# A change to a kernel

A Trainium2 kernel in Tile. Each change is traced through the code before it is run; then its result is given, and at the end why.

## The inputs

From the reference program:

~~~python
D_MODEL = 1024
BATCH = 1
SEQ = 2048
DEPTH = 1
DEC_BATCH = 1
DEC_SEQ = 512
PAST_LEN = 128
D_MIX = D_MODEL
D_RWKV = D_MIX // 2
D_ATTN = D_MIX - D_RWKV
RWKV_HEAD = 64
N_RWKV_HEADS = D_RWKV // RWKV_HEAD
ATTN_HEAD = 64
N_ATTN_HEADS = D_ATTN // ATTN_HEAD
DECAY_LORA = 64
ICLR_LORA = 64
RWKV_COLS = 4 * D_RWKV + DECAY_LORA + ICLR_LORA
ATTN_COLS = 4 * D_ATTN
D_IN = RWKV_COLS + ATTN_COLS
N_DIR = 2
GRID_W = 64
NA_ROWS = 8
NA_COLS = 16
RMS_EPS = 1e-6
LNX_EPS = 64e-5
kernel_name = 'hybrid_rwkv7_natten2d_encoder'
_first_inputs = setup_inputs
_narrow_inputs = setup_inputs
~~~

The reference program's inputs, by name, type and shape:

~~~text
x_prompt: float32 [1, 2048, 1024]
x_sample: float32 [1, 512, 1024]
norm_g: float32 [1, 1024]
w_in: float32 [1, 1024, 4224]
shift_mu: float32 [1, 2176]
w0: float32 [1, 2, 512]
w_up: float32 [1, 2, 64, 512]
a0: float32 [1, 2, 512]
a_up: float32 [1, 2, 64, 512]
k_k: float32 [1, 512]
k_a: float32 [1, 512]
r_k: float32 [1, 8, 64]
lnx_g: float32 [1, 512]
lnx_b: float32 [1, 512]
q_norm_g: float32 [1, 64]
k_norm_g: float32 [1, 64]
rpb: float32 [1, 8, 15, 31]
w_out: float32 [1, 1024, 1024]
~~~

## The kernel

This version passes the check below. Parts that the changes do not touch are left out, as marked.

~~~python
import collections
import numpy as np
import concourse.bass as bass
import concourse.bass_isa as bass_isa
import concourse.tile as tile
from concourse import mybir
F32 = mybir.dt.float32
F32R = mybir.dt.float32r
F16 = mybir.dt.float16
BF16 = mybir.dt.bfloat16
I32 = mybir.dt.int32
AF = mybir.ActivationFunctionType
ALU = mybir.AluOpType
AX = mybir.AxisListType
PSUM = bass.MemoryType.PSUM
DRAM = bass.MemoryType.DRAM
NTOK = 2560
NTILE = 20
HALF_C = 0.5 * float(np.exp(-0.5))
NEG = -1.0e30
IN_NAMES = [
    "x", "wr", "wa", "wo", "ng", "mu", "up", "w0", "a0", "kk", "ka", "rk", "lg", "lb", "gq", "gk",
    "b_top", "b_mid", "b_bot", "b_smp", "ident", "mask", "sgn", "smask", "blk",
]
def tile_order():
    t = np.arange(NTOK).reshape(5, 8, 4, 16).transpose(0, 2, 1, 3)
    return t.reshape(-1)
def score_masks():
    s = np.arange(64)[:, None]
    t = np.arange(64)[None, :]
    out = np.zeros((2, 128, 128), np.float32)
    for d in range(2):
        k, r = (63 - s, 63 - t) if d else (s, t)
        out[d, :64, :64] = s < t
        out[d, :64, 64:] = -1.0 * (s <= r)
        out[d, 64:, :64] = k < t
        out[d, 64:, 64:] = k <= r
    return np.ascontiguousarray(out.transpose(1, 0, 2))
# ... lines 39 to 44 left out
        per = []
# ... lines 46 to 60 left out
def layouts(inp):
# ... lines 62 to 74 left out
    res = {
# ... lines 76 to 82 left out
        "gq": np.tile(a["q_norm_g"], (128, 1)), "gk": np.tile(a["k_norm_g"], (128, 1)),
# ... lines 84 to 86 left out
        "smask": np.tile(np.concatenate([np.zeros(1), np.ones(64)]).astype(np.float32), (128, 8)),
# ... lines 88 to 91 left out
FULL_BELOW = 0.42
class Ref:
    def __init__(self, buf, steps, arr, dt):
        self.buf, self.steps, self.arr, self.dt = buf, steps, arr, dt
    @property
    def shape(self):
        return self.arr.shape
    def __getitem__(self, idx):
        return Ref(self.buf, self.steps + (lambda a: a[idx],), self.arr[idx], self.dt)
    def first_partition(self):
        return (self.arr.ctypes.data - self.buf.arr.ctypes.data) // self.buf.arr.strides[0]
    def run(self):
        n = self.arr.itemsize
        for size, stride in zip(self.arr.shape[::-1], self.arr.strides[::-1]):
            if stride != n:
                break
            n *= size
        return n
    def rearrange(self, pat, **sizes):
        return Ref(self.buf, self.steps + (lambda a: a.rearrange(pat, **sizes),), view_rearrange(self.arr, pat, sizes),
                   self.dt)
    def to_broadcast(self, shape):
        shape = list(shape)
        return Ref(self.buf, self.steps + (lambda a: a.to_broadcast(shape),), np.broadcast_to(self.arr, shape), self.dt)
    def bitcast(self, dt):
        return Ref(self.buf, self.steps + (lambda a: a.bitcast(dt),), self.arr, dt)
    def real(self):
        a = self.buf.real()[:]
        for f in self.steps:
            a = f(a)
        return a
# ... lines 123 to 150 left out
    def __init__(self, make, shape, dt, psum, prior):
        super().__init__(self, (), np.empty(shape, np.dtype("V%d" % mybir.dt.size(dt))), dt)
        self.make, self.psum, self.priors, self.tile = make, psum, prior, None
        self.wrote, self.read, self.before, self.closed = [], [], [], False
    def real(self):
        if self.tile is None:
            self.tile = self.make()
        return self.tile
class Plan:
    ENGINES = ("tensor", "vector", "scalar", "gpsimd", "sync")
    NOTICE = {"tensor": {"tensor": 0.0, "vector": 0.2, "scalar": 0.2, "gpsimd": 0.2, "sync": 0.19},
# ... lines 162 to 165 left out
    def __init__(self, tc):
        self.tc, self.ops, self.boost = tc, [], 0
        self.rings, self.turn, self.held = {}, collections.Counter(), []
        self.cuts, self.kinds, self.areas = [0], {}, {}
    def pool(self, bufs=1, **kw):
        return PlanPool(self, self.tc.alloc_tile_pool(bufs=bufs, **kw), kw.get("space") == PSUM, bufs)
    def lay(self, at, *rings):
        for tag, size, count in rings:
            self.rings.setdefault(tag, []).extend((at + i * size, at + (i + 1) * size) for i in range(count))
            at += count * size
        return at
    def tile(self, shape, dt, name, tag=None, rounded=None):
        ring = self.rings[tag or name]
        lo, hi = ring[self.turn[tag or name] % len(ring)]
        self.turn[tag or name] += 1
        size = int(np.prod(shape[1:])) * mybir.dt.size(dt)
        assert size <= hi - lo, (tag or name, shape)
        rounded = dt == F32R if rounded is None else rounded
        seg = max(c for c in self.cuts if c <= lo)
        top = min([c for c in self.cuts if c > lo] or [max(e for r in self.rings.values() for _, e in r)])
        assert hi <= top, (tag or name, lo, hi, top)
        old = [h for l, e, h in self.held if l < hi and e > lo]
        if self.kinds.setdefault(seg, [rounded, 0, []])[0] != rounded:
            self.kinds[seg] = [rounded, self.kinds[seg][1] + 1, [h for l, e, h in self.held if seg <= l < top]]
        old += [h for h in self.kinds[seg][2] if h not in old]
        turn = self.kinds[seg][1]
        def make():
            if not self.areas:
                self.area = self.tc.alloc_tile_pool(name="sbuf", bufs=1)
            if (seg, turn) not in self.areas:
                self.areas[seg, turn] = self.area.tile([128, (top - seg) // 4], F32, tag=f"s{seg}", name="sbuf", bufs=1)
            a = self.areas[seg, turn][0:shape[0], (lo - seg) // 4:(lo - seg + size) // 4]
            a = a if dt == F32 else a.bitcast(dt)
            if len(shape) == 2:
                return a
            names = "abcdef"[:len(shape) - 1]
            return a.rearrange(f"p ({' '.join(names)}) -> p {' '.join(names)}", **dict(zip(names, shape[1:])))
        b = Buf(make, shape, dt, False, old)
        rest = []
        for l, e, h in self.held:
            if l < hi and e > lo:
                rest += [(l, lo, h)] if l < lo else []
                rest += [(hi, e, h)] if e > hi else []
            else:
                rest.append((l, e, h))
        self.held = rest + [(lo, hi, b)]
        return b
    def release(self):
        if self.areas:
            self.area.release()
    def engine(self, name):
        return PlanEngine(self, name)
    def add(self, eng, call, args, kw):
        out = kw["out"] if "out" in kw else args[0]
        writes = [a for a in (out, kw.get("accum_out")) if isinstance(a, Ref)]
# ... lines 221 to 228 left out
        for refs, wr in ((reads, False), (writes, True)):
            for r in refs:
# ... lines 231 to 233 left out
                for prior in b.priors:
                    b.before = b.before + [q for q, _ in prior.wrote + prior.read]
                    prior.closed = True
                b.priors = ()
                if wr and b.psum:
                    op.deps.update(q for q in b.before if not q.done)
                    b.wrote, b.read = [(op, r.arr)], []
                elif wr:
                    op.deps.update(q for q in b.before if not q.done)
                    b.wrote = [u for u in b.wrote if not same(u[1], r.arr)] + [(op, r.arr)]
                    b.read = [u for u in b.read if not same(u[1], r.arr)]
                else:
                    b.read.append((op, r.arr))
        op.deps.discard(op)
        self.ops.append(op)
        return op
    @staticmethod
    def cost(eng, call, out, reads, kw):
        n = int(np.prod(out.shape[1:]))
        psum = any(r.buf.psum for r in reads)
        if eng == "tensor":
            if call == "transpose" or reads[0].dt != F32:
                return max(n * (2 if call == "transpose" and reads[0].dt == F32 else 1), 60) / 2400.0 + 0.0025
            return max(4 * n, 60) / 2400.0 + 0.005
        if eng == "sync":
            return 0.48
        pointers = sum(1 for r in reads if int(np.prod(r.shape[1:])) == 1)
        if eng == "scalar":
            return 0.053 + n * 0.00083 + (0.0 if psum else 0.042) + 0.093 * (pointers + ("accum_out" in kw))
        if eng == "gpsimd":
            if call == "partition_all_reduce":
                return 0.38
            if call == "memset":
                return 0.03 + n * 0.001
            if call != "tensor_tensor":
                return 0.12 + n * 0.0035
            thin = 0.00168 if any(r.arr.strides[-1] == 0 and r.shape[-1] > 32 for r in reads) else 0.00189 if out.dt == F16 else 0.00212
            return 0.14 + n * thin
        if call == "reciprocal":
            return 0.06 + n * 0.0065
        n = max([n] + [int(np.prod(r.shape[1:])) for r in reads])
        two = call not in ("tensor_copy", "tensor_scalar", "memset")
        return (0.068 + n * (0.00104 if two or psum else 0.00052) + (0.061 if n > 1 else 0) * pointers)
    def run(self):
        import heapq
        ops = self.ops
        for op in ops:
            op.left = 0
            for q in op.deps:
                if not q.done:
                    op.left += 1
                    q.users.append(op)
        clock = dict.fromkeys(self.ENGINES, 0.0)
        future = {e: [] for e in self.ENGINES}
        ready = {e: [] for e in self.ENGINES}
        ready["full"] = []
        array = ArrayClock()
        seen, issued = {}, 0
        dma, lanes = 0.0, collections.deque([0.0] * 7)
        def release(op):
            t = max([0.0] + [q.end + self.NOTICE[q.eng][op.eng] for q in op.deps if q.end is not None])
            heapq.heappush(future[op.eng], (t, op.prio, op.n, op))
        for op in ops:
            if op.left == 0:
                release(op)
        left = len(ops)
        order = []
        while left:
            best = None
            for e in self.ENGINES:
                while future[e] and future[e][0][0] <= clock[e]:
                    t, p, n, op = heapq.heappop(future[e])
                    heapq.heappush(ready["full" if e == "tensor" and op.full() else e], (p, n, op))
                some = ready[e] or e == "tensor" and ready["full"]
                start = clock[e] if some else future[e][0][0] if future[e] else None
                if start is not None and (best is None or start < best[0]):
                    best = (start, e)
            if best is None:
                raise RuntimeError("the plan's buffers wait for each other")
            start, e = best
            queue = ready[e]
            if e == "tensor" and ready["full"] and (not queue or ready["full"][0] < queue[0] or array.wants_full(start)):
                queue = ready["full"]
            if not queue:
                clock[e] = start
                continue
            op = heapq.heappop(queue)[2]
            op.start = start
            if e == "sync":
                op.lane = ("sync", issued % 8)
                issued += 1
                late = {q.lane if q.eng == "sync" else (q.eng,) for q in op.deps
                        if q.turn > seen.get(q.lane if q.eng == "sync" else (q.eng,), -1)}
                for q in op.deps:
                    key = q.lane if q.eng == "sync" else (q.eng,)
                    seen[key] = max(seen.get(key, -1), q.turn)
                op.cost = 0.48 + (0.17 if any(len(k) > 1 for k in late) else 0.0) + (0.04 if any(len(k) == 1 for k in late) else 0.0)
            op.turn = len(order)
            clock[e] = op.end = start + (array.run(start, op) if e == "tensor" else op.cost)
            if e == "sync":
                dma = max(dma, op.end + 0.65) + op.transfer()
                op.end = dma + 0.95
                lanes.append(op.end - 0.05)
                clock[e] = max(clock[e], lanes.popleft())
            op.done = True
            order.append(op)
            left -= 1
            for u in op.users:
                u.left -= 1
                if u.left == 0:
                    release(u)
        with self.tc.manual_schedule():
            for op in order:
                op.issue(self.tc.nc)
        for op in ops:
            op.end = None
            op.deps, op.users = (), []
        self.ops = []
        return max(clock.values())
class ArrayClock:
    WINDOW = 4096 / 1200.0
    OFFSETS = (0.0, -0.25, -0.5, -0.75)
    def __init__(self):
        self.clocks = [[False, o * self.WINDOW, 0.0] for o in self.OFFSETS]
        self.past = collections.deque()
    def advance(self, start):
        for c in self.clocks:
            while c[1] + self.WINDOW <= start:
                c[0] = c[2] / self.WINDOW >= (0.41 if c[0] else 0.77)
                c[1] += self.WINDOW
                c[2] = sum((max(0.0, min(e, c[1] + self.WINDOW) - max(s, c[1]))) * r for s, e, r in self.past)
        while self.past and self.past[0][1] <= start - 2 * self.WINDOW:
            self.past.popleft()
    def wants_full(self, start):
        self.advance(start)
        done = sum((e - max(s, start - self.WINDOW)) * r for s, e, r in self.past if e > start - self.WINDOW)
        return not all(c[0] for c in self.clocks) or done < FULL_BELOW * self.WINDOW
    def run(self, start, op):
        self.advance(start)
        if op.args[0].first_partition():
            return 0.055
        cost = op.cost * (2.0 - sum(c[0] for c in self.clocks) / len(self.clocks))
        rows = op.args[1].shape[0] / 128.0
        self.past.append((start, start + cost, rows))
        for c in self.clocks:
            c[2] += max(0.0, min(start + cost, c[1] + self.WINDOW) - start) * rows
        return cost
def same(a, b):
    return a.shape == b.shape and a.strides == b.strides and a.ctypes.data == b.ctypes.data
def overlap(a, b):
    try:
        return np.shares_memory(a, b, max_work=300)
    except np.exceptions.TooHardError:
        return True
class Op:
    __slots__ = ("gid", "n", "eng", "call", "args", "kw", "cost", "prio", "deps", "users", "left", "start", "end",
                 "done", "lane", "turn")
    def __init__(self, n, eng, call, args, kw, cost, prio):
        self.n, self.eng, self.call, self.args, self.kw, self.cost, self.prio = n, eng, call, args, kw, cost, prio
        self.deps, self.users, self.left, self.end, self.done = set(), [], 0, None, False
    def full(self):
        return self.args[1].shape[0] == 128 and not self.args[0].first_partition()
    def transfer(self):
        refs = [a for a in self.args if isinstance(a, Ref)]
        return refs[0].arr.nbytes / (1.8e5 if min(a.run() for a in refs) < 512 else 3.6e5) + \
            (0.17 if any(a.shape[0] == 64 for a in refs) else 0.0)
    def issue(self, nc):
        real = lambda a: a.real() if isinstance(a, Ref) else a
        getattr(getattr(nc, self.eng), self.call)(*[real(a) for a in self.args],
                                                  **{k: real(v) for k, v in self.kw.items()})
class PlanEngine:
    def __init__(self, plan, name):
        self.plan, self.name = plan, name
    def __getattr__(self, call):
        return lambda *args, **kw: self.plan.add(self.name, call, args, kw)
class PlanPool:
    def __init__(self, plan, pool, psum, bufs):
        self.plan, self.pool, self.psum, self.bufs, self.turns = plan, pool, psum, bufs, {}
    def tile(self, shape, dt, name, tag=None, bufs=None):
        tag, bufs = tag or name, bufs or self.bufs
        turn = self.turns.setdefault(tag, [])
        b = Buf(lambda: self.pool.tile(shape, dt, tag=tag, name=name, bufs=bufs), shape, dt, self.psum,
                turn[-bufs:][:1] if len(turn) >= bufs else ())
        turn.append(b)
        return b
    def release(self):
        self.pool.release()
AHEAD = {'chain': 5000, 'finish': -300, 'inverse': -254, 'prep': 300, 'feed': 300, 'out': -1277, 'block': -1500, 'later': -519, 'gate': -772}
def memory(plan):
    KB = 1024
    lay = plan.lay
    at = lay(0, ("idt", 512, 1), ("bkt", 512, 1), ("wsm", 288, 1), ("mut", 96, 1), ("hmu", 96, 1), ("omu", 96, 1),
             *[(t, 32, 1) for t in ("ngt", "ang", "kkt", "vsc", "w0t", "a0t", "kat", "rkt", "lgt", "lbt", "sgt", "oka")])
    at = lay(at, *[(t, 32, 2) for t in ("wpam", "wpgs", "wsam", "wsgs", "sums")], ("m", 32, 4))
    end = lay(at, *[(t, 32, 2) for t in ("ss", "rsrx", "rstx", "waam", "wags", "hs")], ("wam", 32, 3),
              *[(t, 32, 1) for t in ("gm", "g8", "rsrg", "rstg")], *[(t, 64, 2) for t in ("ssq", "rsrn", "rstn")])
    end = max(end, lay(at, ("rs", 128, 2), ("gt", 32, 6), ("junk", 32, 4),
                       *[(t, 32, 2) for t in ("mean", "var", "rsrf", "rstf")]))
    K = end
    X = K + 40 * KB
    A = X + 80 * KB
    lay(K, ("kT", 40 * KB, 1))
    lay(X, *[(f"x{i}{b}", 8 * KB, 1) for b in (4, 0, 1, 2, 3) for i in "hl"])
    ub = A + 70 * KB
    end = ub + 6 * 2080
    plan.cuts += [X, X + 8 * KB, X + 16 * KB, X + 24 * KB, A, A + 4 * KB, A + 8 * KB, A + 12 * KB, A + 16 * KB,
                  A + 50 * KB, A + 54 * KB, A + 58 * KB, ub, end]
    lay(A, ("xt", 4 * KB, 8), ("z", 4 * KB, 2), ("jk", 2 * KB, 1), ("w256", 8 * KB, 1), ("wah", 4 * KB, 2),
        ("zh", 4 * KB, 1), ("wal", 4 * KB, 2), ("w256", 8 * KB, 1), ("gz", KB, 3), ("gain", 256, 1), ("gkt", 256, 1),
        ("idh", 256, 1))
    lay(end, ("sq", KB, 2))
    lay(A, ("bt", 2 * KB, 4), ("qh", 2 * KB, 2), ("ql", 2 * KB, 2), ("bt", 2 * KB, 1), ("vh", KB, 5), ("vl", KB, 5),
        ("w128", 4 * KB, 1), ("pe", 2 * KB, 3), ("o", 2 * KB, 2), ("sg", 2 * KB, 1), ("ph", KB, 3), ("pl", KB, 3),
        ("wph", 2 * KB, 2), ("wpl", 2 * KB, 2), ("wsh", 2 * KB, 1), ("wsl", 2 * KB, 1), ("sm", 2 * KB, 4),
        ("ub", 2080, 6))
    lay(K, ("SC", 4 * KB, 7), ("AT", 2 * KB, 4), ("X", 4 * KB, 1))
    lay(A, ("lw0", 2 * KB, 1), ("lw1", 2 * KB, 1), ("uph0", KB, 1), ("upl0", KB, 1), ("uph1", KB, 1), ("upl1", KB, 1),
        ("rt", 2 * KB, 2), ("kt", 2 * KB, 2), ("smt", 2080, 1), ("s2", 2080, 1), ("Em", 2080, 1), ("E", 2080, 1),
        ("tha", 2 * KB, 1), ("AK", 2 * KB, 2), ("mkt", KB, 1), ("st", 512, 4), ("rkb", 512, 2),
        ("QR", 2 * KB, 5), ("bs", 2 * KB, 1), ("tmp", KB, 1), ("zs0", 512, 2), ("zs1", 512, 2))
    lay(A + 50 * KB, ("wrh", 2 * KB, 2), ("wrl", 2 * KB, 2), ("AT", 2 * KB, 1), ("QR", 2 * KB, 1))
    lay(end, ("fy", 2 * KB, 1))
    lay(X, ("xx", 4 * KB, 4), ("wrh", 2 * KB, 2), ("wrl", 2 * KB, 2), ("UV", 2 * KB, 6), ("yt", 2 * KB, 3),
        ("QR", 2 * KB, 6), ("AT", 2 * KB, 5), ("SC", 4 * KB, 3), ("rd", 4 * KB, 1))
    lay(A, ("wl", 2 * KB, 4), ("ml", 2 * KB, 4))
def encoder_layer(tc, x, wr, wa, wo, ng, mu, up, w0, a0, kk, ka, rk, lg, lb, gq, gk,
                  b_top, b_mid, b_bot, b_smp, ident, mask, sgn, smask, blk, y):
    plan = Plan(tc)
    T, V, S, G, D = (plan.engine(e) for e in Plan.ENGINES)
    biases = [b_top, b_mid, b_mid, b_bot, b_smp]
    dr = plan.pool(name="dr", bufs=1, space=DRAM)
    ps = plan.pool(name="ps", bufs=1, space=PSUM)
    banks = {"z": 2, "u": 2, "in": 1, "acc": 2, "inv": 1}
    def bank(tag, shape=(128, 512), dt=F32):
        return ps.tile(list(shape), dt, tag=tag, name="b_" + tag, bufs=banks[tag])
    turns = collections.Counter()
    def spare():
        turns["spare"] += 1
        return ("u", "u", "in")[turns["spare"] % 3]
    tile = plan.tile
    memory(plan)
    def const(src, shape, name):
        t = tile(shape, F32, name=name)
        D.dma_start(t, src)
        return t
    plan.boost = 10 ** 6
# ... lines 480 to 489 left out
    ang = tile([128, 8], F32, name="ang")
    V.scalar_tensor_tensor(out=ang, in0=ngt, scalar=-1.0, in1=ngt, op0=ALU.mult, op1=ALU.max)
    hmu = tile([128, 17], F32, name="hmu")
    omu = tile([128, 17], F32, name="omu")
    V.tensor_scalar(out=hmu, in0=mut, scalar1=0.5, scalar2=None, op0=ALU.mult)
    V.tensor_scalar(out=omu, in0=mut, scalar1=-1.0, scalar2=1.0, op0=ALU.mult, op1=ALU.add)
    def dram(shape, name, dt=F32):
        return dr.tile(shape, dt, name=name)
# ... lines 498 to 508 left out
    def rsqrt(v, n, tag):
        r = tile([128, n], F32, tag="rsr" + tag, name="rsq_r")
        t = tile([128, n], F32, tag="rst" + tag, name="rsq_t")
        V.tensor_scalar(out=r[:].bitcast(I32), in0=v[:].bitcast(I32), scalar1=1, scalar2=-1,
                        op0=ALU.logical_shift_right, op1=ALU.bitwise_xor)
        V.tensor_scalar(out=r[:].bitcast(I32), in0=r[:].bitcast(I32), scalar1=0x5F3759E0, scalar2=None, op0=ALU.add)
        for _ in range(3):
            V.scalar_tensor_tensor(out=t, in0=r, scalar=-0.5, in1=r, op0=ALU.mult, op1=ALU.mult)
            V.tensor_tensor(out=t, in0=t, in1=v, op=ALU.mult)
            V.scalar_tensor_tensor(out=r, in0=t, scalar=1.5, in1=r, op0=ALU.add, op1=ALU.mult)
        return r
    def natural(ap):
        return ap.rearrange("p (r t c) -> p t r c", t=4, c=16)
    def tiled(ap):
        return ap.rearrange("p (t r c) -> p t r c", t=4, c=16)
    def wprep(src, n, tag, m1=None, w=None):
        if w is None:
            w = tile([128, 8, n], F32, tag="w%d" % n, name="w_" + tag)
            D.dma_start(w, src)
        am = tile([128, 8], F32, tag=tag + "am", name="am")
        V.tensor_reduce(out=am, in_=w, op=ALU.max, axis=AX.X, apply_absolute_value=True)
        V.tensor_tensor(out=am, in0=am, in1=ang, op=ALU.mult)
        m1 = tile([128, 4], F32, tag=tag + "m", name="m1") if m1 is None else m1
        V.tensor_reduce(out=m1[:, 0:1], in_=am, op=ALU.max, axis=AX.X)
        G.partition_all_reduce(m1[:, 1:2], m1[:, 0:1], 128, bass_isa.ReduceOp.max)
        V.tensor_scalar(out=m1[:, 1:2], in0=m1[:, 1:2], scalar1=1e-20, scalar2=None, op0=ALU.max)
        V.reciprocal(m1[:, 2:3], m1[:, 1:2])
        gs = tile([128, 8], F32, tag=tag + "gs", name="gs")
        V.tensor_scalar(out=gs, in0=ngt, scalar1=m1[:, 2:3], scalar2=2.0 ** 14, op0=ALU.mult, op1=ALU.mult)
        V.tensor_scalar(out=m1[:, 3:4], in0=m1[:, 1:2], scalar1=2.0 ** -24, scalar2=None, op0=ALU.mult)
# ... lines 539 to 541 left out
        S.copy(out=hi, in_=w)
        G.tensor_tensor(out=lo, in0=w, in1=hi, op=ALU.subtract)
# ... lines 544 to 552 left out
    V.tensor_tensor(out=gain, in0=gain, in1=gkt, op=ALU.mult)
    gm = tile([128, 4], F32, name="gm")
    V.tensor_reduce(out=gm[:, 0:1], in_=gain, op=ALU.max, axis=AX.X, apply_absolute_value=True)
    V.tensor_scalar(out=gm[:, 1:2], in0=gm[:, 0:1], scalar1=2.0 ** 28, scalar2=None, op0=ALU.max)
    V.reciprocal(gm[:, 1:2], gm[:, 1:2])
    V.tensor_scalar(out=gm[:, 1:2], in0=gm[:, 1:2], scalar1=2.0 ** 25, scalar2=None, op0=ALU.mult)
    g8 = tile([128, 1], F32, name="g8")
    V.tensor_scalar(out=g8, in0=gm[:, 0:1], scalar1=2.0 ** -20, scalar2=2.0 ** 28, op0=ALU.max, op1=ALU.min)
    V.tensor_scalar(out=g8, in0=g8, scalar1=0.125, scalar2=None, op0=ALU.mult)
    gr = rsqrt(g8, 1, "g")
    V.tensor_tensor(out=gm[:, 2:3], in0=g8, in1=gr, op=ALU.mult)
    V.tensor_scalar(out=gain, in0=gain, scalar1=gm[:, 1:2], scalar2=gr, op0=ALU.mult, op1=ALU.mult)
    idh = tile([128, 128], F16, name="idh")
    S.copy(out=idh, in_=idt)
# ... lines 567 to 601 left out
    def attn_weights(gi, kind, e):
        hi, lo, m1 = wprep(wa[gi, e], 256, "wa", w=w_first if (gi, e) == (1, 0) else None)
        hs = None
        if kind == "v":
            V.tensor_scalar(out=vsc[:, e:e + 1], in0=m1[:, 1:2], scalar1=2.0 ** -20, scalar2=None, op0=ALU.mult)
        if kind == "g":
            hs = tile([128, 1], F32, tag="hs", name="hs")
            V.tensor_scalar(out=hs, in0=m1[:, 3:4], scalar1=0.5, scalar2=None, op0=ALU.mult)
        return kind, e, hi, lo, m1, hs
# ... lines 611 to 681 left out
    for g in groups[2:]:
        W = attn_weights(*g)
# ... lines 684 to 697 left out
    def rwkv_weights(gi):
        hi, lo, m1 = wprep(wr[gi], 128, "wp" if gi < 5 else "ws", wsm[:, gi])
        if gi >= 5:
            D.dma_start(wsd[gi][0], hi)
            D.dma_start(wsd[gi][1], lo)
        return hi, lo
    def rwkv_group(gi, hi, lo):
        return {"gi": gi, "p": (gi - 1) // 4, "part": "krvg"[(gi - 1) % 4] if gi else "l", "hi": hi, "lo": lo,
                "m1": wsm[:, gi]}
# ... lines 707 to 714 left out
        S.activation(out=natural(ub[:, 1:513]), in_=tiled(pa[:]), func=AF.Copy, scale=W["m1"][:, 3:4])
# ... lines 716 to 731 left out
        G.tensor_tensor(out=sm, in0=ub[:, 0:512], in1=ub[:, 2:514], op=ALU.add)
        z = temp([128, 512], "zz")
        S.activation(out=z, in_=ub[:, 1:513], func=AF.Copy, scale=omu[:, gi:gi + 1])
        V.scalar_tensor_tensor(out=z, in0=sm, scalar=hmu[:, gi:gi + 1], in1=z, op0=ALU.mult, op1=ALU.add)
# ... lines 736 to 768 left out
    BTN, PEN = 5, 3
# ... lines 770 to 773 left out
            def vblock(g):
                if g not in vb:
                    vb[g] = [tile([128, 512], F16, tag=n, name=n) for n in ("vh", "vl")]
                    for t, src in zip(vb[g], vad):
                        D.dma_start(t, src[g * 256:(g + 1) * 256].rearrange("(r c) e -> r c e", c=64)[:, w0c:w0c + 32])
                return vb[g]
# ... lines 780 to 790 left out
                sums = tile([128, 8], F32, tag="sums", name="sums")
# ... lines 792 to 839 left out
    for gi in range(5):
        W = rwkv_group(gi, *rwkv_weights(gi))
# ... lines 842 to 852 left out
    for _ in tasks:
# ... lines 854 to 857 left out
    rkt = const(rk, [128, 4], "rkt")
    lgt = const(lg, [128, 4], "lgt")
    lbt = const(lb, [128, 4], "lbt")
    mkt = const(mask, [128, 2, 128], "mkt")
    sgt = const(sgn, [128, 1], "sgt")
    smt = const(smask, [128, 520], "smt")
    for t in (w0t, a0t, kat, rkt, lgt, lbt):
        V.tensor_scalar(out=t, in0=t, scalar1=0.5, scalar2=None, op0=ALU.mult)
    oka = tile([128, 4], F32, name="oka")
    V.tensor_scalar(out=oka, in0=kat, scalar1=-1.0, scalar2=1.0, op0=ALU.mult, op1=ALU.add)
    s2 = tile([128, 8, 65], F32, name="s2")
    G.memset(s2[:, :, 0:1], 0.0)
    sts = [[], []]
    for d in range(2):
        for i in range(2):
            t = tile([128, 128], F32, tag="st", name=f"st{d}_{i}")
            G.memset(t, 0.0)
            sts[d].append(t)
    turn = [0, 0]
    bd = [[dram([2, 128, 512], f"bd{p}_{b}") for b in range(5)] for p in range(4)]
    yd = [[dram([128, 512], f"yd{p}_{b}") for b in range(5)] for p in range(4)]
    steps = []
    for p in range(4):
        steps.append((p, (4, 4)))
        for i in range(4):
            steps.append((p, (i, 3 - i)))
    lora, ydone, state, rkb = {}, set(), {}, {}
    chunks = lambda ap: ap.rearrange("p (c s) -> p c s", s=64)
    def prep(p, d, b, W=G, take="acc"):
        J = {"p": p, "d": d, "b": b, "first": b in ((0, 4), (3, 4))[d]}
        rt = tile([128, 8, 64], F32, tag="rt", name="rt")
        kt = tile([128, 8, 64], F32, tag="kt", name="kt")
        if (p, d) not in lora:
            u = tile([128, 2, 128], F32, tag="tha", name="upt")
            D.dma_start(u, up[:, p, d])
            uh, ul = (tile([128, 2, 128], F32R, tag=f"up{n}{d}", name="up" + n) for n in "hl")
# ... lines 894 to 896 left out
        uh, ul = lora[p, d]
        lw = [tile([128, 512], F32, tag=f"lw{i}", name="lw", rounded=True) for i in range(2)]
        for i in range(2):
            D.dma_start(lw[i], zl[b][i].rearrange("h l s -> (h l) s"))
# ... lines 901 to 904 left out
        pw = bank(take)
        T.matmul(pw, ul[0:64, 0], lw[0][0:64], start=True, stop=False)
        T.matmul(pw, uh[:, 0], lw[0], start=False, stop=True)
        S.activation(out=s2[:, :, 1:65], in_=chunks(pw[:]), func=AF.Tanh, scale=0.5, bias=w0t[:, i:i + 1])
        pb = bank(take)
        T.matmul(pb, ul[0:64, 1], lw[1][0:64], start=True, stop=False)
        T.matmul(pb, uh[:, 1], lw[1], start=False, stop=True)
        tha = tile([128, 8, 64], F32, tag="tha", name="tha")
        S.activation(out=tha, in_=chunks(pb[:]), func=AF.Tanh, scale=0.5, bias=a0t[:, i:i + 1])
        V.tensor_scalar(out=s2[:, :, 1:65], in0=s2[:, :, 1:65], scalar1=1.0, scalar2=None, op0=ALU.add)
        Em = tile([128, 8, 65], F32, tag="Em", name="Em")
        flat = Em[:].rearrange("p c s -> p (c s)")
        V.tensor_tensor_scan(flat, smt, s2[:].rearrange("p c s -> p (c s)"), 0.0, ALU.mult, ALU.add)
        E = tile([128, 8, 65], F32, tag="E", name="E")
        S.activation(out=E[:].rearrange("p c s -> p (c s)"), in_=flat, func=AF.Exp, scale=HALF_C)
        S.activation(out=flat, in_=flat, func=AF.Exp, scale=-HALF_C)
        J["g"] = gt = tile([128, 8], F32, tag="gt", name="gt")
        G.tensor_copy(gt, Em[:, :, 64])
        half = lambda shape, tag: tile([128, 4] + shape, F32, tag=tag, name=tag)
        kd = kt
        J["QR"], J["SC"], J["AT"] = {}, {}, {}
        AK = {}
        if d == 0:
# ... lines 928 to 930 left out
        halves = [(c // 4, slice(c, c + 4)) for c in ((0, 4), (4, 0))[d]]
        for i, cs in halves:
            QR, A = J["QR"][i], AK[i] = half([2, 64], "QR"), half([2, 64], "AK")
# ... lines 934 to 936 left out
        S.activation(out=tha, in_=tha, func=AF.Identity, scale=kat[:, p:p + 1], bias=oka[:, p:p + 1])
        W.tensor_tensor(out=kd, in0=kt, in1=tha, op=ALU.mult)
        for i, cs in halves:
            QR, A = J["QR"][i], AK[i]
# ... lines 941 to 946 left out
        both = lambda ap: ap.rearrange("p a s -> p (a s)")
        for i, cs in halves:
            QR, A = J["QR"][i], AK[i]
            SC = J["SC"][i] = half([2, 128], "SC")
# ... lines 951 to 958 left out
            AT = J["AT"][i] = half([128], "AT")
# ... lines 960 to 964 left out
    def inverse(jobs):
        p = jobs[0]["p"]
        ad = dr.tile([64, 1024], F32, tag="ad", name="ad", bufs=2)
# ... lines 968 to 974 left out
        X = tile([128, 32, 32], F32, tag="X", name="X")
# ... lines 976 to 979 left out
        for d, J in enumerate(jobs):
            D.dma_start(rm[32 * d:32 * d + 32], ssd[p][J["b"]][d].rearrange("c h (k t) -> (c h k) t", t=32))
        V.tensor_scalar(out=rm, in0=rm, scalar1=1e-24, scalar2=2.0, op0=ALU.max, op1=ALU.mult)
        V.reciprocal(rm, rm)
        V.tensor_copy(rs, rm)
        V.tensor_scalar(out=rm, in0=rm, scalar1=-1.0, scalar2=None, op0=ALU.mult)
        tmp = tile([64, 256], F32, tag="tmp", name="tmp")
        bc = lambda ap, n, m: ap.to_broadcast([64, n, m])
        V.tensor_tensor(out=X, in0=mt.rearrange("p s t -> p t s"), in1=bc(rm[:, :, None], 32, 32), op=ALU.mult)
        for i in range(1, 31):
            n = 31 - i
            prod = tmp[:, 0:n * i].rearrange("p (s t) -> p s t", t=i)
            V.tensor_tensor(out=prod, in0=bc(X[:, i + 1:32, i:i + 1], n, i),
                            in1=bc(X[:, i:i + 1, 0:i], n, i), op=ALU.mult)
            V.tensor_tensor(out=X[:, i + 1:32, 0:i], in0=X[:, i + 1:32, 0:i], in1=prod, op=ALU.add)
        G.memset(X.rearrange("p s t -> p (s t)")[:, 0:1024:33], 1.0)
        V.tensor_tensor(out=mt.rearrange("p s t -> p t s"), in0=X, in1=bc(rs[:, None, :], 32, 32), op=ALU.mult)
        G.tensor_tensor(out=X, in0=X, in1=bc(rs[:, None, :], 32, 32), op=ALU.mult)
        td = dr.tile([2, 64, 1024], F32, tag="td", name="td", bufs=2)
        D.dma_start(td[0], X.rearrange("p s t -> p (s t)"))
        D.dma_start(td[1], mt.rearrange("p s t -> p (s t)"))
        for d, J in enumerate(jobs):
            t_ = td[0, 32 * d:32 * d + 32].rearrange("(u k) (s t) -> k s u t", k=2, t=32)
            tt = td[1, 32 * d:32 * d + 32].rearrange("(u k) (s t) -> k s u t", k=2, t=32)
            SU = {i: units(SC[:]) for i, SC in J["SC"].items()}
# ... lines 1005 to 1011 left out
            for u in range(16):
                T.matmul(pb[32:64, 32 * u:32 * u + 32], SU[u // 8][0:32, u % 8, 32:64], t11[:, u], start=True, stop=True)
            S.activation(out=bs[32:64].rearrange("p u t -> p (u t)"), in_=pb[32:64], func=AF.Copy, scale=-1.0)
            pb = bank("inv")
            for u in range(16):
                T.matmul(pb[0:32, 32 * u:32 * u + 32], bs[32:64, u], SU[u // 8][32:64, u % 8, 32:64],
                         start=True, stop=True)
            J["UV"] = {}
            src = vtok[p][J["b"]].rearrange("(c s) d -> s c d", s=64)
            for i, t in SU.items():
                S.copy(out=t[0:32, :, 32:64], in_=pb[0:32, 256 * i:256 * i + 256].rearrange("p (u t) -> p u t", t=32))
                UV = J["UV"][i] = tile([128, 4, 128], F32, tag="UV", name="UV")
                D.dma_start(UV[64:128], src[:, 4 * i:4 * i + 4])
    def next_state(d):
        turn[d] = (turn[d] + 1) % 2
        return sts[d][turn[d]]
    def chain_chunk(J, c, yt):
        d, gt = J["d"], J["g"]
        QR, SC, AT, UV = (J[k][c // 4] for k in ("QR", "SC", "AT", "UV"))
        last_of_job = c == (7 if d == 0 else 0)
        S0 = None if J["first"] and c == (0 if d == 0 else 7) else state[d]
        halves = ((slice(0, 64), slice(0, 64)), (slice(64, 128), slice(64, 128)))
        if d == 1 and S0 is not None and c == 7:
            s = next_state(d)
            for l, q in halves:
                V.tensor_scalar(out=s[l, q], in0=S0[l, q], scalar1=gt[l, 7:8], scalar2=None, op0=ALU.mult)
            S0 = s
        gcol = c if d == 0 else c - 1
        pz, pu = bank("z"), bank("u")
        if S0 is not None:
            T.matmul(pz[:, 0:128], QR[:, c % 4].rearrange("p a s -> p (a s)"), S0, start=True, stop=False)
        for h in range(2):
            l0 = 64 * h
            T.matmul(pz[0:64, l0:l0 + 64], SC[64:128, c % 4, h, 0:64], UV[64:128, c % 4, l0:l0 + 64],
                     start=S0 is None, stop=S0 is None or h == 1)
        zs = tile([64, 128], F32, tag=f"zs{d}", name="zs")
        S.copy(out=zs, in_=pz[0:64, 0:128])
        for h in range(2):
            l0 = 64 * h
            T.matmul(pu[0:64, l0:l0 + 64], SC[0:64, c % 4, h, 0:64], zs[:, l0:l0 + 64], start=True, stop=True)
        S.copy(out=UV[0:64, c % 4], in_=pu[0:64, 0:128])
        for h in range(2):
            l0 = 64 * h
            T.matmul(pu[l0:l0 + 64, 128:192], AT[:, c % 4, l0:l0 + 64], UV[:, c % 4, l0:l0 + 64], start=True, stop=True)
        S1 = next_state(d)
        scale = not (d == 1 and last_of_job)
        for l, q in halves:
            src = pu[l, 128:192]
            if S0 is None:
                if scale:
                    V.tensor_scalar(out=S1[l, q], in0=src, scalar1=gt[l, gcol:gcol + 1], scalar2=None, op0=ALU.mult)
                else:
                    V.tensor_copy(S1[l, q], src)
            elif scale:
                junk = tile([128, 1], F32, tag="junk", name="junk")
                V.tensor_tensor_reduce(out=S1[l, q], in0=src, in1=S0[l, q], scale=gt[l, gcol:gcol + 1], scalar=0.0,
                                       op0=ALU.add, op1=ALU.max, accum_out=junk[l])
            else:
                V.tensor_tensor(out=S1[l, q], in0=src, in1=S0[l, q], op=ALU.add)
        state[d] = S1
        for h in range(2):
            l0 = 64 * h
            T.matmul(pz[64:128, l0:l0 + 64], SC[:, c % 4, h, 64:128], UV[:, c % 4, l0:l0 + 64],
                     start=S0 is None, stop=S0 is None or h == 1)
        r0, y0 = 64 * (c % 2), (c // 2) * 128
        S.copy(out=yt[r0:r0 + 64, y0:y0 + 128], in_=pz[64:128, 0:128])
    def finish_job(J, t, E):
        p, b = J["p"], J["b"]
        if (p, b) not in ydone:
            ydone.add((p, b))
            D.dma_start(yd[p][b], t)
            return
        rd = tile([128, 2, 512], F32, tag="rd", name="rd")
        D.dma_start(rd, bd[p][b].rearrange("d p s -> p d s"))
        V.tensor_tensor(out=rd[:, 0], in0=rd[:, 0], in1=rd[:, 1], op=ALU.add)
        pb = bank("inv")
        if p not in rkb:
            rkb[p] = tile([128, 128], F32, tag="rkb", name="rkb")
            V.tensor_scalar(out=rkb[p], in0=bkt, scalar1=rkt[:, p:p + 1], scalar2=None, op0=ALU.mult)
        T.matmul(pb, rkb[p], rd[:, 0], start=True, stop=True)
        vt, gt = rd[:, 1], rd[:, 0]
        D.dma_start(vt, zvg[p][b][0])
        D.dma_start(gt, zvg[p][b][1])
        V.tensor_tensor(out=vt, in0=pb, in1=vt, op=ALU.mult)
        y1 = tile([128, 512], F32, tag="fy", name="fy")
        D.dma_start(y1, yd[p][b])
        E.tensor_tensor(out=t, in0=t, in1=y1, op=ALU.add)
        t3 = t[:].rearrange("p (g e) -> p g e", e=64)
        mean = tile([128, 8], F32, tag="mean", name="mean")
        V.tensor_reduce(out=mean, in_=t3, op=ALU.add, axis=AX.X)
        V.tensor_scalar(out=mean, in0=mean, scalar1=1.0 / 64, scalar2=None, op0=ALU.mult)
        E.tensor_tensor(out=t3, in0=t3, in1=mean[:, :, None].to_broadcast([128, 8, 64]), op=ALU.subtract)
        sq = y1
        S.activation(out=sq, in_=t, func=AF.Square)
        var = tile([128, 8], F32, tag="var", name="var")
        V.tensor_reduce(out=var, in_=sq[:].rearrange("p (g e) -> p g e", e=64), op=ALU.add, axis=AX.X)
        V.tensor_scalar(out=var, in0=var, scalar1=1.0 / 64, scalar2=64e-5, op0=ALU.mult, op1=ALU.add)
        rs = rsqrt(var, 8, "f")
        E.tensor_tensor(out=t3, in0=t3, in1=rs[:, :, None].to_broadcast([128, 8, 64]), op=ALU.mult)
# ... lines 1111 to 1113 left out
        yn = sq
        S.activation(out=yn, in_=pt, func=AF.Identity, scale=lgt[:, p:p + 1], bias=lbt[:, p:p + 1])
        E.tensor_tensor(out=yn, in0=yn, in1=vt, op=ALU.add)
        E.tensor_tensor(out=tiled(vt), in0=natural(yn[:]), in1=natural(gt), op=ALU.mult)
        D.dma_start(mixd[b][:, :, 7 if p == 3 else p].rearrange("j c t -> c j t"), vt.rearrange("c (j t) -> c j t", t=128))
    N = len(steps)
    J = {}
    VD = {0: (1,)}
    def do_prep(n):
        if n < N:
            p, bs = steps[n]
            J[n] = [prep(p, d, bs[d], (V if d in VD.get(n, ()) else G), "acc" if n else "u") for d in range(2)]
    def do_inverse(n):
        if n < N:
            inverse(J[n])
# ... lines 1129 to 1150 left out
    def out_weights(ks, e):
        spots = ["wrh"] * 4 + ["wrl"] * 4 + ["ub"] * 6 if len(ks) > 1 else ["wl", "wl"]
        ws = {}
        for k in ks:
            w = tile([128, 512], F32, tag="sm", name="wst")
            D.dma_start(w, wo[:, (0, 1, 2, 4, 5, 6, 7, 3)[k], e * 512:(e + 1) * 512])
            hi, lo = (tile([128, 512], F32R, tag=spots.pop(0), name="wo") for _ in range(2))
            S.copy(out=hi, in_=w)
            V.tensor_tensor(out=lo, in0=w, in1=hi.bitcast(F32), op=ALU.subtract)
            ws[k] = (hi, lo)
        return ws
    def products(pa, groups, ws):
        todo = [(m, ws[k][w]) for mh, ml, k in groups for m, w in ((ml, 0), (mh, 1), (mh, 0))]
        for j, (m, w) in enumerate(todo):
            T.matmul(pa, m, w, start=j == 0, stop=j == len(todo) - 1)
# ... lines 1166 to 1170 left out
        S.copy(out=mh, in_=m)
        V.tensor_tensor(out=ml, in0=m, in1=mh.bitcast(F32), op=ALU.subtract)
# ... lines 1173 to 1177 left out
        V.tensor_tensor(out=xt, in0=pa, in1=xt, op=ALU.add)
# ... lines 1179 to 1181 left out
        t = tile([128, 1024], F32, tag="SC", name="yo")
# ... lines 1183 to 1186 left out
        S.copy(out=mh[:, 0], in_=m[:, 0])
        V.tensor_tensor(out=ml[:, 0], in0=m[:, 0], in1=m[:, 1], op=ALU.subtract)
# ... lines 1189 to 1198 left out
    def out_ahead(count, two):
        for j in range(count):
            if not units:
                return
            e, i = units.pop(0)
            if e not in ow:
                ow[e] = out_weights(range(7), e)
            out_tile(i, e, ow[e], "acc" if two and j % 2 else "in", 7)
    def stage(name, f, *args):
        plan.boost = AHEAD[name]
        f(*args)
        plan.boost = 0
    def do_chain(n):
        ys = [tile([128, 512], F32, tag="yt", name="yt") for _ in range(2)]
        for c in range(8):
            chain_chunk(J[n][0], c, ys[0])
            chain_chunk(J[n][1], 7 - c, ys[1])
        return ys
# ... lines 1217 to 1243 left out
def kernel(**inputs):
# ... lines 1245 to 1248 left out
    arrays, args = {}, []
    for name in IN_NAMES:
        arrays[f"in_{name}_dram"] = host[name]
        args.append(nc.dram_tensor(f"in_{name}_dram", host[name].shape, mybir.dt.from_np(host[name].dtype),
                                   kind="ExternalInput").ap())
    args.append(nc.dram_tensor("out_0_dram", (NTILE, 128, 1024), F32, kind="ExternalOutput").ap())
# ... lines 1255 to 1262 left out
~~~

## The check

Each version is built for the chip and then run in the instruction-level simulator with its race detector on. The run must end, and the outputs must be finite and agree with the reference within bounds. A version can fail by a data race, a semaphore race, a deadlock, NaN or inf, wrong values, a read of memory that it has not written, or a refusal by the build. The simulator fills memory that was never written with NaN and refuses most reads of bytes that still belong to an earlier tile. Tile gives a tile its slot at its first write; tiles of one tag take their slots in the order in which the code first writes them, while other ready work may be reordered; a deadlock over slots is found when the kernel is built. The race detector takes semaphore waits and drains, with what follows from them, as order. Queue order serves between TensorE's matmuls and transposes, except in the row-tile case below; on another engine it does not order a compute instruction's write after an earlier compute instruction's read, whatever the distance. It also counts as data races, when nothing orders them, two engines on one PSUM bank and 32-partition quadrant, reads included; two matmuls from different row tiles of one tiling mode into one bank and quadrant; and two Pool instructions in which different Q7 cores both read or both write the same 16 partitions, the cores being counted from each operand's start partition. A wait on an engine's compute instruction covers its earlier compute instructions. Most reads of SBUF or PSUM bytes last written under another tensor's name are refused, padding included.

## Change 1, to the kernel above

~~~diff
--- before.py
+++ after.py
@@ -449,7 +449,7 @@
     lay(K, ("SC", 4 * KB, 7), ("AT", 2 * KB, 4), ("X", 4 * KB, 1))
     lay(A, ("lw0", 2 * KB, 1), ("lw1", 2 * KB, 1), ("uph0", KB, 1), ("upl0", KB, 1), ("uph1", KB, 1), ("upl1", KB, 1),
         ("rt", 2 * KB, 2), ("kt", 2 * KB, 2), ("smt", 2080, 1), ("s2", 2080, 1), ("Em", 2080, 1), ("E", 2080, 1),
-        ("tha", 2 * KB, 1), ("AK", 2 * KB, 2), ("mkt", KB, 1), ("st", 512, 4), ("rkb", 512, 2),
+        ("tha", 2 * KB, 1), ("AK", 2 * KB, 2), ("mkt", KB, 1), ("st", 256, 4), ("rkb", 512, 2),
         ("QR", 2 * KB, 5), ("bs", 2 * KB, 1), ("tmp", KB, 1), ("zs0", 512, 2), ("zs1", 512, 2))
     lay(A + 50 * KB, ("wrh", 2 * KB, 2), ("wrl", 2 * KB, 2), ("AT", 2 * KB, 1), ("QR", 2 * KB, 1))
     lay(end, ("fy", 2 * KB, 1))
@@ -870,9 +870,7 @@
     sts = [[], []]
     for d in range(2):
         for i in range(2):
-            t = tile([128, 128], F32, tag="st", name=f"st{d}_{i}")
-            G.memset(t, 0.0)
-            sts[d].append(t)
+            sts[d].append(tile([128, 64], F32, tag="st", name=f"st{d}_{i}"))
     turn = [0, 0]
     bd = [[dram([2, 128, 512], f"bd{p}_{b}") for b in range(5)] for p in range(4)]
     yd = [[dram([128, 512], f"yd{p}_{b}") for b in range(5)] for p in range(4)]
@@ -1030,48 +1028,41 @@
         QR, SC, AT, UV = (J[k][c // 4] for k in ("QR", "SC", "AT", "UV"))
         last_of_job = c == (7 if d == 0 else 0)
         S0 = None if J["first"] and c == (0 if d == 0 else 7) else state[d]
-        halves = ((slice(0, 64), slice(0, 64)), (slice(64, 128), slice(64, 128)))
+        heads = [(h, slice(64 * h, 64 * h + 64)) for h in range(2)]
         if d == 1 and S0 is not None and c == 7:
             s = next_state(d)
-            for l, q in halves:
-                V.tensor_scalar(out=s[l, q], in0=S0[l, q], scalar1=gt[l, 7:8], scalar2=None, op0=ALU.mult)
+            V.tensor_scalar(out=s, in0=S0, scalar1=gt[:, 7:8], scalar2=None, op0=ALU.mult)
             S0 = s
         gcol = c if d == 0 else c - 1
         pz, pu = bank("z"), bank("u")
         if S0 is not None:
-            T.matmul(pz[:, 0:128], QR[:, c % 4].rearrange("p a s -> p (a s)"), S0, start=True, stop=False)
-        for h in range(2):
-            l0 = 64 * h
-            T.matmul(pz[0:64, l0:l0 + 64], SC[64:128, c % 4, h, 0:64], UV[64:128, c % 4, l0:l0 + 64],
+            for h, l in heads:
+                T.matmul(pz[:, l], QR[l, c % 4].rearrange("p a s -> p (a s)"), S0[l], start=h == 0, stop=False)
+        for h, l in heads:
+            T.matmul(pz[0:64, l], SC[64:128, c % 4, h, 0:64], UV[64:128, c % 4, l],
                      start=S0 is None, stop=S0 is None or h == 1)
         zs = tile([64, 128], F32, tag=f"zs{d}", name="zs")
         S.copy(out=zs, in_=pz[0:64, 0:128])
-        for h in range(2):
-            l0 = 64 * h
-            T.matmul(pu[0:64, l0:l0 + 64], SC[0:64, c % 4, h, 0:64], zs[:, l0:l0 + 64], start=True, stop=True)
+        for h, l in heads:
+            T.matmul(pu[0:64, l], SC[0:64, c % 4, h, 0:64], zs[:, l], start=True, stop=True)
         S.copy(out=UV[0:64, c % 4], in_=pu[0:64, 0:128])
-        for h in range(2):
-            l0 = 64 * h
-            T.matmul(pu[l0:l0 + 64, 128:192], AT[:, c % 4, l0:l0 + 64], UV[:, c % 4, l0:l0 + 64], start=True, stop=True)
-        S1 = next_state(d)
-        scale = not (d == 1 and last_of_job)
-        for l, q in halves:
-            src = pu[l, 128:192]
-            if S0 is None:
-                if scale:
-                    V.tensor_scalar(out=S1[l, q], in0=src, scalar1=gt[l, gcol:gcol + 1], scalar2=None, op0=ALU.mult)
-                else:
-                    V.tensor_copy(S1[l, q], src)
-            elif scale:
-                junk = tile([128, 1], F32, tag="junk", name="junk")
-                V.tensor_tensor_reduce(out=S1[l, q], in0=src, in1=S0[l, q], scale=gt[l, gcol:gcol + 1], scalar=0.0,
-                                       op0=ALU.add, op1=ALU.max, accum_out=junk[l])
-            else:
-                V.tensor_tensor(out=S1[l, q], in0=src, in1=S0[l, q], op=ALU.add)
+        for h, l in heads:
+            T.matmul(pu[l, 128:192], AT[:, c % 4, l], UV[:, c % 4, l], start=True, stop=True)
+        S1, new = next_state(d), pu[:, 128:192]
+        scale = gt[:, gcol:gcol + 1] if d == 0 or not last_of_job else None
+        if S0 is None and scale is not None:
+            V.tensor_scalar(out=S1, in0=new, scalar1=scale, scalar2=None, op0=ALU.mult)
+        elif S0 is None:
+            V.tensor_copy(S1, new)
+        elif scale is not None:
+            junk = tile([128, 1], F32, tag="junk", name="junk")
+            V.tensor_tensor_reduce(out=S1, in0=new, in1=S0, scale=scale, scalar=0.0, op0=ALU.add, op1=ALU.max,
+                                   accum_out=junk)
+        else:
+            V.tensor_tensor(out=S1, in0=new, in1=S0, op=ALU.add)
         state[d] = S1
-        for h in range(2):
-            l0 = 64 * h
-            T.matmul(pz[64:128, l0:l0 + 64], SC[:, c % 4, h, 64:128], UV[:, c % 4, l0:l0 + 64],
+        for h, l in heads:
+            T.matmul(pz[64:128, l], SC[:, c % 4, h, 64:128], UV[:, c % 4, l],
                      start=S0 is None, stop=S0 is None or h == 1)
         r0, y0 = 64 * (c % 2), (c // 2) * 128
         S.copy(out=yt[r0:r0 + 64, y0:y0 + 128], in_=pz[64:128, 0:128])
~~~

### Trace

1. The diff, hunk by hunk.
- Hunk 1 (`memory`): ring `st` goes from 4 slots of 512 B to 4 of 256 B; `rkb`, `QR`, `bs`, `tmp`, `zs0`, `zs1` move down by 1024 B.
- Hunk 2: the four state tiles become `[128, 64]` fp32; the four `G.memset(t, 0.0)` go.
- Hunk 3 (`chain_chunk`): the rescale of `S0` becomes one VectorE op; the single `QR`·`S0` matmul into bank tag `z` becomes two with 64 rows each; the state update from `pu[:, 128:192]` (tag `u`) becomes one op on 128 partitions; the other matmul loops are rewritten with `l` for `l0:l0 + 64`.

2. Does the shifted layout cross a cut? Offsets from `A`: `lw0`, `lw1` end at 4096; four `up` slots at 8192; `rt` at 12288; `kt` at 16384. Four areas of 2080 end at 24704; `tha` 26752; `AK` 30848; `mkt` 31872. Now `st` ends at 32896, `rkb` 33920, `QR` 44160, `bs` 46208, `tmp` 47232, `zs0` 48256, `zs1` 49280. The cuts are `A + 16 * KB` = 16384 and `A + 50 * KB` = 51200, so every moved slot lies inside one segment and `assert hi <= top` holds. The tile size is 64 × 4 = 256 B, equal to the slot, which satisfies `assert size <= hi - lo`.

3. The moved slots overlay other earlier tiles than before. `Plan.tile` computes `old = [h for l, e, h in self.held if l < hi and e > lo]` from addresses and passes it as the priors; `add` makes the first write depend on `b.before`. All these slots are views of the one area tile of the segment. The overlap is therefore followed by address, and the shift opens no gap.

4. Who writes the state before its first read, with the memsets gone? Run d = 0, step `(0, (4, 4))`: b = 4 is in `(0, 4)`, so `first` holds, and at c = 0 `S0` is None. `next_state` gives `sts[0][1]`; `scale = gt[:, 0:1]`; `V.tensor_scalar(out=S1, in0=new, ...)` writes all 128 × 64. At c = 1, `S0 = sts[0][1]`, `S1 = sts[0][0]`, written whole by `tensor_tensor_reduce`. At c = 7, gcol = 7, same branch. For d = 1: c = 7 is first, gcol = 6, whole write; c = 3 has gcol = 2; c = 0 has `scale` None and takes the plain add. In a later, non-first job, c = 7 writes `s` whole from `S0`, then `S1` flips back to the other tile. The memsets supplied the off-diagonal zeros, which no longer exist, and the waits they carried pass to the first VectorE write through step 3's priors. No unwritten byte is read.

5. Is `new` fully written? `T.matmul(pu[l, 128:192], AT[:, c % 4, l], UV[:, c % 4, l], ...)` writes partitions 0–63 for h = 0 and 64–127 for h = 1, both with operands on all 128 rows from partition 0. The merged VectorE op has one PSUM tensor input (`new`), one SBUF tensor input (`S0`), and `scale` and `junk` on 128 partitions from partition 0. That meets the Trainium skill, page "PSUM — Partial Sum Buffer", which allows one PSUM tensor input per VectorE instruction. `scale` is None only for d = 1 at c = 0, matching the old `not (d == 1 and last_of_job)`.

6. Do the two new matmuls give the old values? Old: `pz[m, n]` summed over 128 rows of a block-diagonal `S0`, so columns 0–63 took rows 0–63 and columns 64–127 took rows 64–127. New: h = 0 gives `pz[:, 0:64]` from `QR[0:64]`, shape [64, 128], and `S0[0:64]`, shape [64, 64]; h = 1 gives `pz[:, 64:128]` from `QR[64:128]` and `S0[64:128]`. Both operands of each start on the same partition. `start=h == 0`: the first clears the bits of the bank on all four quadrants and sets columns 0–63; the second finds columns 64–127 clear and overwrites. The later `start=S0 is None` matmuls then add on set bits in columns 0–127. The arithmetic and the written-bits agree with the old code.

7. Which PE tiles do these two matmuls use? The Trainium skill, page "TensorE: Matmul & The Clock Gate", states that the row position follows the start partition of the two SBUF operands and the column position follows the output. h = 0: 64 rows from partition 0, output on 128 partitions. h = 1: 64 rows from partition 64, output on 128 partitions. Both have the same tile size, 64 rows by 128 columns, and different row tiles. Both write the one tile `pz = bank("z")`, a single bank, on partitions 0–127, so they share quadrants 0, 1, 2 and 3. That the columns are disjoint does not separate them: the PSUM page keeps accesses apart by bank and quadrant, and says different row tiles must be synchronised by software.

8. Does any wait stand between them? Both are TensorE instructions with the same inputs, `QR` and `state[d]`. Each waits for VectorE's write of `S0` and for the release of the bank, and those waits are met before h = 0 starts. h = 1 reads nothing that is produced from h = 0: the first reader of `pz` is `S.copy(out=zs, in_=pz[0:64, 0:128])`, after both. The printed `Op.issue` emits the bare instruction; the plan's `deps` only fix issue order. The dependency lines of `add` are partly left out. Tile gives these two TensorE instructions queue order only, and the check does not accept queue order across row tiles of one tiling mode in one bank and quadrant. Other matmuls that the plan may slot in between add order only if one waits on another engine's work that follows from h = 0; nothing printed forces that for every chunk.

9. How often, and when first? The pair is issued whenever `S0 is not None`: for p = 0, step 0, chunk c = 1 of d = 0 or c = 6 of d = 1 is the first. Per p there are 5 steps × 16 chunks = 80, less 4 first chunks (two per direction), so 76; over four p, 304 pairs. One pair without an intervening wait suffices for the report.

10. Remaining matmuls into `pz`. `pz[0:64, l]` from `SC[64:128, ...]` uses rows 64–127 with a 64-partition output, a 64 × 64 tile, both heads on the same row tile. Against h = 0 of the new pair it is another row position but another tiling mode, and it comes after the pair in any case. The last group, `pz[64:128, l]`, uses all 128 rows and follows the `UV[0:64]` copy, which follows from `zs`, so it is ordered by semaphores. The `pu[0:64, l]` pair both use rows 0–63, and the `AT` pair waits on `S.copy(out=UV[0:64, c % 4], ...)`, which read them.

11. Weighing. Layout, first writes, operand legality and values close in steps 2–6. The fault is the pair `T.matmul(pz[:, l], QR[l, c % 4]..., S0[l], ...)`: two row tiles of one mode into one bank and all four quadrants, with queue order alone between them. The forecast is that the build succeeds and the race detector reports a PSUM bank conflict at the first chunk that carries a state. A pass would need a wait between the two in all 304 pairs, which no printed line supplies.

Verdict before the run: it fails with a data race (chance of passing: 6 in 100).

### Result

The version failed with a data race.

~~~text
PsumBankConflict: PSUM bank conflict (core 0): PE WRITE(b_z_11979) and the earlier PE WRITE(b_z_11979) both use PSUM bank 3, partitions 0-31, and nothing orders them: the earlier instruction is PE instruction #14365 and engine PE is only synchronized with PE instructions through #14364. PSUM collision: two Tensor Engine matmuls from different row tiles (stationary operands at SBUF partitions 0 and 64, tiling mode 64x128) write the same PSUM bank quadrant (partitions 0-127 and 0-127) without ordering. The PE array runs different row tiles of one tiling mode concurrently; on trn2 this is NRT error 1004 (PSUM_COLLISION) at 4 or more fp32 columns per matmul and silently wrong sums at 1-2 columns.
Prior Instruction I-11980 :  PE Matmult wait:S[Activation_49]>=852 out=[dt.float32@b_z_11979_set:[[512, 128], [1, 64]]] in=[dt.float32@sbuf_65_set+3936:[[8704, 64], [1, 64]], dt.float32@sbuf_65_set+4512:[[8704, 64], [1, 128]]] start_tensor_calc=True stop_tensor_calc=False tile_size=(64, 128) tile_position=(0, 0) 
Current Instruction I-11982 :  PE Matmult out=[dt.float32@b_z_11979_set+64:[[512, 128], [1, 64]]] in=[dt.float32@sbuf_65_set+560992:[[8704, 64], [1, 64]], dt.float32@sbuf_65_set+561568:[[8704, 64], [1, 128]]] start_tensor_calc=False stop_tensor_calc=False tile_size=(64, 128) tile_position=(64, 0) 
~~~

## Trying a fix

Steps 7 and 8 found this fault. `b_z_11979` is `pz`; I-11980 is h = 0, tile_position (0, 0), and I-11982 is h = 1, tile_position (64, 0), both 64x128. I-11982 carries no wait, and PE synchronization stops at #14364, before #14365. A repair can order the second after the first.

~~~diff
--- before.py
+++ after.py
@@ -1036,12 +1036,10 @@
         gcol = c if d == 0 else c - 1
         pz, pu = bank("z"), bank("u")
-        if S0 is not None:
-            for h, l in heads:
+        zs = tile([64, 128], F32, tag=f"zs{d}", name="zs")
+        for h, l in heads:
+            if S0 is not None:
                 T.matmul(pz[:, l], QR[l, c % 4].rearrange("p a s -> p (a s)"), S0[l], start=h == 0, stop=False)
-        for h, l in heads:
-            T.matmul(pz[0:64, l], SC[64:128, c % 4, h, 0:64], UV[64:128, c % 4, l],
-                     start=S0 is None, stop=S0 is None or h == 1)
-        zs = tile([64, 128], F32, tag=f"zs{d}", name="zs")
-        S.copy(out=zs, in_=pz[0:64, 0:128])
+            T.matmul(pz[0:64, l], SC[64:128, c % 4, h, 0:64], UV[64:128, c % 4, l], start=S0 is None, stop=True)
+            S.copy(out=zs[:, l], in_=pz[0:64, l])
         for h, l in heads:
             T.matmul(pu[0:64, l], SC[0:64, c % 4, h, 0:64], zs[:, l], start=True, stop=True)
~~~

Head 0's ScalarE copy waits for its matmuls, and head 1's first write waits for that copy because Tile orders two engines on one bank. This orders all 304 pairs without another bank or more SBUF. Column bits still give overwrite, then add. The cost is 320 more copies. The remaining risk is that the plan's left-out dependency lines do not keep head 1 behind a read of disjoint columns; the one-entry `b.wrote` makes that unlikely. Chance of passing: 87 in 100.

The patched version passed the check.

The pass confirms that a wait now stands between the row tiles, and that the 256 B state slots, the merged updates and the missing memsets are sound; the patched version was not run on a chip. The patch cures the fault. In return, head 1's products into `pz` now wait for head 0's copy, and two copies into `zs` stand where one stood. That the plan keeps head 1 behind the copy was inferred over left-out lines of `add`; the pass bears it out. The printed code shows no other such pair.

## Why change 1 failed

The rule that decides the case stands in the Trainium skill, page "PSUM — Partial Sum Buffer": different row tiles of one tiling mode must not write one bank and quadrant unsynchronised, and disjoint columns do not help. At 64 columns a chip would likely raise error 1004 (not run). Before the change one 128-row matmul did the product, and a block-diagonal `S0`, its zeros from `G.memset(t, 0.0)`, kept the heads apart.

The trace in hindsight. Steps 7 and 8 decided it.

Step 8 has one clause that the message does not bear out: "Each waits for VectorE's write of `S0` and for the release of the bank". The first of the two instructions carries one wait, on a ScalarE semaphore, and the second carries none. The same step names `state[d]` as an input of every pair; in a non-first job of d = 1 at c = 7 the input is the rescaled tile `s`. This does not touch the verdict.

The offsets of step 2 and the 76 and 304 pairs of step 9 recount correctly. Steps 3, 4 and 8 leaned on the left-out dependency lines of `add`; the failing run settles step 8's doubt, since no wait was placed between the pair it names. The patched version keeps the layout, first writes and merged operands of steps 2 to 5 and passes with them. Its values agree with the reference, which bears out the split by head in step 6, though with the matmuls in another order. No second fault showed.

To carry over. When a change splits one matmul along the contraction rows, so that the operands start at different SBUF partitions, check whether the pieces have the same tile size and write the same PSUM bank and quadrant. Disjoint columns and TensorE queue order do not separate such row tiles; a wait through another engine's work between them does.
